# A change to a kernel

A Trainium2 kernel in raw Bass. Each change is traced through the code before it is run; then its result is given, and at the end why.

## The inputs

From the reference program:

~~~python
D_MODEL = 1024
BATCH = 1
SEQ = 256
DEPTH = 1
DEC_BATCH = 8
DEC_SEQ = 8
PAST_LEN = 2048
PAGE_SIZE = 128
MIX_WIDTH = D_MODEL
RET_WIDTH = MIX_WIDTH // 2
RET_HEADS = 4
RET_HEAD_DIM = RET_WIDTH // RET_HEADS
MLSTM_WIDTH = MIX_WIDTH - RET_WIDTH
MLSTM_HEADS = 4
MLSTM_HEAD_DIM = MLSTM_WIDTH // MLSTM_HEADS
CONV_WIDTH = 4
CHUNK = 128
ROPE_BASE = 10000.0
N_EXPERTS = 32
TOP_K = 4
D_FF = D_MODEL
SWIGLU_LIMIT = 7.0
SWIGLU_ALPHA = 1.702
EXPERT_BLOCK = 128
N_MOD = 6
EPS = 1e-6
PROJ_SIZES = (RET_WIDTH, RET_WIDTH, RET_WIDTH, RET_WIDTH, 2 * MLSTM_WIDTH, MLSTM_WIDTH, MLSTM_WIDTH, MLSTM_HEADS, MLSTM_HEADS)
PROJ_COLS = sum(PROJ_SIZES)
kernel_name = 'hybrid_retention_mlstm_moe_step'
_drawn_inputs = setup_inputs
def setup_inputs(seed: int = 0) -> dict:
    key = jax.random.key(seed)
    ks = iter(jax.random.split(key, 32))
    f32 = jnp.float32
    def nrm(shape, scale):
        return jax.random.normal(next(ks), shape, f32) * scale
    return {
        'x_prompt': nrm((BATCH, SEQ, D_MODEL), 1.0),
        'x_sample': nrm((DEC_BATCH, DEC_SEQ, D_MODEL), 1.0),
        'c_prompt': nrm((BATCH, D_MODEL), 1.0),
        'c_sample': nrm((DEC_BATCH, D_MODEL), 1.0),
        'state_ret': nrm((DEPTH, DEC_BATCH, RET_HEADS, RET_HEAD_DIM, RET_HEAD_DIM), 0.5),
        'state_mlstm_c': nrm((DEPTH, DEC_BATCH, MLSTM_HEADS, MLSTM_HEAD_DIM, MLSTM_HEAD_DIM), 0.5),
        'state_mlstm_n': nrm((DEPTH, DEC_BATCH, MLSTM_HEADS, MLSTM_HEAD_DIM), 0.5),
        'state_mlstm_m': nrm((DEPTH, DEC_BATCH, MLSTM_HEADS), 1.0),
        'state_conv': nrm((DEPTH, DEC_BATCH, CONV_WIDTH - 1, 2 * MLSTM_WIDTH), 1.0),
        'w_mod': nrm((DEPTH, D_MODEL, N_MOD * D_MODEL), 0.5 * D_MODEL ** -0.5),
        'b_mod': nrm((DEPTH, N_MOD * D_MODEL), 0.02),
        'g_mix': 1.0 + nrm((DEPTH, D_MODEL), 0.02),
        'g_ffn': 1.0 + nrm((DEPTH, D_MODEL), 0.02),
        'w_in': nrm((DEPTH, D_MODEL, PROJ_COLS), D_MODEL ** -0.5),
        'b_igate': nrm((DEPTH, MLSTM_HEADS), 0.1),
        'b_fgate': jnp.linspace(3.0, 6.0, MLSTM_HEADS, dtype=f32)[None, :] + nrm((DEPTH, MLSTM_HEADS), 0.1),
        'w_conv': nrm((DEPTH, CONV_WIDTH, 2 * MLSTM_WIDTH), CONV_WIDTH ** -0.5),
        'b_conv': nrm((DEPTH, 2 * MLSTM_WIDTH), 0.02),
        'g_ret': 1.0 + nrm((DEPTH, RET_HEADS, RET_HEAD_DIM), 0.02),
        'g_mlstm': 1.0 + nrm((DEPTH, MLSTM_HEADS, MLSTM_HEAD_DIM), 0.02),
        'w_out': nrm((DEPTH, MIX_WIDTH, D_MODEL), MIX_WIDTH ** -0.5),
        'w_router': nrm((DEPTH, D_MODEL, N_EXPERTS), D_MODEL ** -0.5),
        'b_router': nrm((DEPTH, N_EXPERTS), 0.01),
        'w_up': nrm((DEPTH, N_EXPERTS, D_MODEL, 2 * D_FF), D_MODEL ** -0.5),
        'b_up': nrm((DEPTH, N_EXPERTS, 2 * D_FF), 0.02),
        'w_down': nrm((DEPTH, N_EXPERTS, D_FF, D_MODEL), D_FF ** -0.5),
        'b_down': nrm((DEPTH, N_EXPERTS, D_MODEL), 0.02),
        'g_final': 1.0 + nrm((D_MODEL,), 0.02),
    }
def setup_inputs(seed=0):
    import zlib
    import numpy as np
    out = dict(_drawn_inputs(seed))
    spreads = {}
    factors = {'g_ffn': 3.414,
     'g_ret': 7.69,
     'g_mlstm': 8.0,
     'b_router': 5.831,
     'b_up': 8.0,
     'b_down': 33.583,
     'g_final': 9.349}
    for name, (base, spread) in spreads.items():
        noise = np.random.default_rng([zlib.crc32(name.encode()), seed]).standard_normal(out[name].shape)
        drawn = base * np.exp(spread * noise) if base else spread * noise
        out[name] = __import__('jax').numpy.asarray(drawn.astype(out[name].dtype))
    for name, factor in factors.items():
        out[name] = (out[name] * factor).astype(out[name].dtype)
    return out
~~~

## The kernel

This version passes the check below. Parts that the changes do not touch are left out, as marked.

~~~python
import numpy as np
import concourse.bass as bass
from concourse import mybir
from contextlib import ExitStack
D = 1024
KD = D // 128
SEQ, NSEQ, TS = 256, 8, 8
NTOK = SEQ + NSEQ * TS
NT = 3
ROWS = [128, 128, 64]
H = 4
HD = 128
# ... lines 13 to 19 left out
ROUNDS = -(-NTOK // BIG_BLOCK)
# ... lines 21 to 23 left out
def constant_tables():
# ... lines 25 to 27 left out
    t["ident"] = np.eye(128, dtype=f)
    t["ones"] = np.ones((128, 128), f)
    low = i[None, :] <= i[:, None]
    same = (i[:, None] // TS) == (i[None, :] // TS)
# ... lines 32 to 35 left out
    t["maskS"] = sm[:, :64].copy()
    t["maskST"] = np.ascontiguousarray(sm.T)[:, :64].copy()
    t["triS"] = (low & same).T.astype(f)[:, :64].copy()
# ... lines 39 to 43 left out
    pos = np.stack([i, i + 128, PAST + i % TS], 1).astype(f)
# ... lines 45 to 48 left out
    idx = np.stack([i, i, i % TS], 1).astype(f)
    length = np.array([128, 128, TS], f)
    t["qdec"] = np.exp(lg * (idx[:, :, None] + 1)).astype(f).reshape(128, NT * H)
    t["kdec"] = (np.exp(lg * (length[None, :, None] - 1 - idx[:, :, None])) * f(SCALE)).astype(f).reshape(128, NT * H)
    t["seqmask"] = ((i[:, None] // TS) == np.arange(NSEQ)[None, :]).astype(f)
    t["quadmask"] = ((i[:, None] // TS) % 4 == np.arange(4)[None, :]).astype(f)
# ... lines 55 to 59 left out
def gate_selectors():
    s = np.zeros((128, 4, NTOK), np.float32)
    cond = np.concatenate([np.zeros(SEQ, int), 1 + np.arange(NSEQ * TS) // TS])
    for t in range(4):
        s[32 * t + cond, t, np.arange(NTOK)] = 1
    return s.reshape(128, 4 * NTOK)
def build(nc, a):
# ... lines 67 to 72 left out
    with ctx:
        WORDS = 53200
        mem = ctx.enter_context(nc.sbuf_tensor("mem", [128, WORDS], F32))
        psum = ctx.enter_context(nc.psum_tensor("psum", [128, 8, 512], F32))
        def at(off, *shape):
            n = int(np.prod(shape))
            assert off + n <= WORDS, (off, shape)
            v = mem[:, off:off + n]
            if len(shape) == 1:
                return v
            names = "abcd"[:len(shape)]
            return v.rearrange(f"p ({' '.join(names)}) -> p {' '.join(names)}",
                               **{k: s for k, s in zip(names, shape)})
# ... lines 86 to 111 left out
        ident = K("ident")
# ... lines 113 to 125 left out
        m0all = at(take(32), NSEQ, H)
# ... lines 127 to 135 left out
        gate = at(take(NT * 33), NT, 33)
# ... lines 137 to 156 left out
        hT = at(o, KD, NTOK)
        comb = at(o + 1280, 2, H, HD + 1)
        xg = at(o, KD, 128)
        Pg = at(o + 1024, NT, 128); G = at(o + 1408, NTOK)
        o += KD * NTOK
        modr = at(o, 12, 128)
        yd = at(o, 2, 512)
        gateA_p = at(o, D); gateA_s = at(o + D, 512)
# ... lines 165 to 171 stand in the diff
        brow_late = at(o + 1024, 512); modr_late = at(o, 4, 128); nrm = at(o + 512, H, 128); o += 1536
        gateF_p = at(o, D); gateF_s = at(o + D, D)
        xpp = at(o, KD, 3 + SEQ); xps = at(o + KD * (3 + SEQ), KD, NSEQ, 3 + TS)
        o += KD * (3 + SEQ) + KD * NSEQ * (3 + TS)
        o5 = o
        qkT = at(o, KD, NTOK); o += KD * NTOK
        rT = at(o, KD, NTOK); xnT = rT; o += KD * NTOK
        x2 = at(o5, NT, D)
        lgT = at(o5 + 6144, NTOK)
        bias = at(o5 + 3072, 768)
# ... lines 182 to 188 stand in the diff
        vaug = at(o, NT, H, HD + 1); o += NT * H * (HD + 1)
        Wm = at(o, NT, H, 128); o += 1536
        tmpA = at(o, H, 128); wg = at(o, KD, 32); o += 512
        assert o <= WORDS, o
        o = 4 * SLOT
        S0_near = at(o, 2, NSEQ, HD + 1); brow = at(o, 512)
        o += 2 * NSEQ * (HD + 1)
        QM = at(o, 2, NSEQ, 72); QMF = at(o, 2, 576); o += 1152
        vmask0 = at(o, 2, 4, HD); convrow = at(o, D); lgTm = at(o, NTOK); o += 1024
# ... lines 198 to 203 left out
        mlS = at(o, H, NSEQ); o += 32
# ... lines 205 to 207 left out
        def S0(i):
            return S0_near[:, i] if i < 2 else at(2 * SLOT + (i - 2) * NSEQ * (HD + 1), NSEQ, HD + 1)
        SMALL, STORES = 7, 6
        LAST_ORDER = (2, 0, 1)
# ... lines 212 to 219 left out
        def S(name):
            if name not in sems:
                sems[name] = ctx.enter_context(nc.semaphore(name))
            return sems[name]
# ... lines 224 to 254 left out
        def flat(bank0, n):
            return psum[:, bank0:bank0 + -(-n // 512), :].rearrange("p b n -> p (b n)")[:, 0:n]
        def rows_of(t):
            return flat(2 if t < 2 else 6, D)
# ... lines 259 to 301 left out
        def tok(t):
            return slice(128 * t, 128 * t + ROWS[t])
        block = ctx.enter_context(nc.Block())
        @block.sync
        def _(sp):
            sp.dma_start(crow[0:1, :], a["c_prompt"]).then_inc(S("c_in"), 16)
            sp.dma_start(crow[1:9, :], a["c_sample"]).then_inc(S("c_in"), 16)
            sp.dma_start(ident, a["tables"][:, 0:128]).then_inc(S("tables_in"), 16)
# ... lines 310 to 313 left out
            for n in range(NCH):
# ... lines 315 to 318 left out
                if n == 14:
# ... lines 320 to 322 left out
                    rows = a["gate_rows"].rearrange("r (n u c) -> r n u c", n=4, u=4)
                    for u in range(4):
                        sp.dma_start(rows[:, :, u, :], gst[32 * u:32 * u + 32]).then_inc(S("gates_out"), 16)
                    sp.wait_ge(S("gates_out"), 16 * 4)
                    sp.dma_start(gateF_p, a["gate_rows"][0:1, D:2 * D].to_broadcast([128, D])).then_inc(S("gates_in"), 16)
                    sp.dma_start(gateA_p, a["gate_rows"][0:1, 0:D].to_broadcast([128, D])).then_inc(S("gates_in"), 16)
                    sp.dma_start(gateF_s[0:64, :], a["gate_rows"][1:1 + NSEQ, D:2 * D].unsqueeze(1).to_broadcast([NSEQ, TS, D]))                        .then_inc(S("gates_in"), 16)
# ... lines 330 to 332 left out
                if n == 6:
                    sp.dma_start(at(C0 + 128, CW - 128), a["tables"][:, 128:CW]).then_inc(S("more_tables_in"), 16)
                    selectors = a["selectors"].rearrange("p (u t) -> p u t", u=4)
                    sp.dma_start(selS, selectors[:, :, SEQ:NTOK]).then_inc(S("sel_in"), 16)
# ... lines 337 to 342 left out
                    sp.dma_start(m0tok[0:NSEQ * TS, :], a["state_mlstm_m"][0].unsqueeze(1).to_broadcast([NSEQ, TS, H]))\
# ... lines 344 to 361 left out
            def load_last(its):
                for i, c in enumerate(DOWN_ORDER):
                    sp.wait_ge(piece_done[i // 2], its)
# ... lines 365 to 392 left out
            def store_rows():
                for i, t in enumerate(LAST_ORDER):
# ... lines 395 to 397 left out
                    sp.dma_start(dst, x2[0:ROWS[t], t, :]).then_inc(S("y_out"), 16)
# ... lines 399 to 413 left out
        def _(pe):
# ... lines 415 to 449 left out
            def mod_transposed(n):
# ... lines 451 to 453 left out
                pe.transpose(psum[:, q % BANKS, 0:128], modr[:, n, :], ident).then_inc(S("projected"), 1)
# ... lines 455 to 517 left out
            pe.transpose(psum[:, q % BANKS, 0:32], nrow[0:32, :], ident[0:32, 0:32]).then_inc(S("projected"), 1)
# ... lines 519 to 664 left out
            def state_sample(i):
# ... lines 666 to 674 left out
                for u in range(2):
                    rows = slice(32 * u, 32 * u + 32)
# ... lines 677 to 715 left out
            def out_product(t, u, ks=range(KD)):
# ... lines 717 to 720 left out
                for k in ks:
# ... lines 722 to 725 left out
                    for v in range(2):
                        last = pe.matmul(psum[64 * v:64 * v + 64, 6 + u, 0:256], hT[:, k, tok(t)],
# ... lines 728 to 730 left out
            def turn_normed(t):
# ... lines 732 to 735 left out
                for k in range(KD):
                    last = pe.transpose(flat(0, D)[:, 128 * k:128 * k + n], yfin[0:n, t, 128 * k:128 * k + 128],
                                        ident[0:n, 0:n])
                last.then_inc(S("xn2_turned"), 1)
            def route_tile(t):
# ... lines 741 to 743 left out
                for k in range(KD):
                    g = k % 4
                    last = pe.matmul(psum[32 * g:32 * g + 32, 4, tok(t)], wr[:, k, :], hT[:, k, tok(t)],
                                     start=(k < 4), stop=(k >= 4))
                last.then_inc(S("routerT"), 1)
            def turn_logits(t):
# ... lines 750 to 753 left out
                pe.matmul(psum[0:n, 5, 32 * t:32 * t + 32], lgT[:, tok(t)], K("fold"), start=True, stop=True)\
                    .then_inc(S("logits"), 1)
            def turn_rows(t):
# ... lines 757 to 762 left out
                for k in range(KD):
                    last = pe.transpose(rows_of(t)[0:ROWS[t], 128 * k:128 * k + 128], hT[:, k, tok(t)], ident)
# ... lines 765 to 792 left out
            pe.transpose(psum[0:32, 2, 0:128], nT[:, 1, :], ident)
            pe.transpose(psum[0:4, 2, 128:256], Cst[:, 1, :, HD], ident).then_inc(S("n_rows"), 1)
            pe.wait_ge(S("late_copied"), 4)
            for j in range(4):
                last = pe.transpose(psum[:, 3, 128 * j:128 * j + 128], modr_late[:, j, :], ident)
# ... lines 798 to 828 left out
            def gather_first():
# ... lines 830 to 834 left out
                for part in range(3):
                    for t in range(NT):
                        pe.wait_ge(S(f"part{part}"), t + 1)
                        for k in range(KD):
                            last = pe.matmul(psum[:, 4 + k // 4, 128 * (k % 4):128 * (k % 4) + 128],
                                             h2p[:, part, t, dealt(k)], P[:, t, :],
                                             start=False, stop=(part == 2 and t == NT - 1 and k % 4 == 3))
                last.then_inc(S("gathered"), 1)
            def gather(i, count, turned, e=None):
                def products(slots):
                    pe.wait_ge(S("P_ready"), i + 1)
                    for k in range(KD):
                        for part in range(3):
                            for t in range(NT):
                                last = pe.matmul(psum[:, 4 + k // 4, 128 * (k % 4):128 * (k % 4) + slots],
                                                 h2p[:, part, t, dealt(k)], P[:, t, 0:slots],
                                                 start=(part == 0 and t == 0), stop=(part == 2 and t == NT - 1))
# ... lines 852 to 865 left out
            def up_products(slots, weights):
                if slots in (32, 96):
                    w = weights.rearrange("p (l n) -> p l n", l=2)
                    return [(psum[32 * q:32 * q + 32, g, :], slice(32 * g, 32 * g + 32), w[:, :, 256 * q:256 * q + 256])
                            for g in range(slots // 32) for q in range(4)]
                if slots == 64:
                    return [(psum[64 * q:64 * q + 64, lin, :], slice(0, 64),
                             weights[:, D * lin + 512 * q:D * lin + 512 * q + 512])
                            for lin in range(2) for q in range(2)]
                return [(psum[:, b, :], slice(0, 128), weights[:, 512 * b:512 * b + 512]) for b in range(4)]
# ... lines 876 to 889 left out
            def turn_activations(it, slots):
                pe.wait_ge(S("act_ready"), it + 1)
                for j in range(KD * slots // 128):
                    last = pe.transpose(flat(4, D)[:, 128 * j:128 * j + 128],
                                        gt_.rearrange("p u (w i h) -> p u w h i", w=2, h=2)[:, j // 4, j // 2 % 2, j % 2, :],
                                        ident)
                last.then_inc(S("act_turned"), 1)
            def down(it, slots, end=False, acts=actT):
                first = 4 if end else 6
                def place(c, *shape):
                    return last_slot(DOWN_ORDER.index(c), *shape) if end else down_slot(c, *shape)
                home = 0 if end else UP
# ... lines 902 to 905 left out
                for u in range(2):
                    pe.matmul(psum[0:slots, first + u, :], bsel_down[:, 0:slots],
                              bparts[:, 2 * D + 512 * u:2 * D + 512 * u + 512], start=True, stop=False)
                last = [None] * DOWN
                for j in range(pieces):
                    for u in range(2):
                        for q in range(tiles):
# ... lines 913 to 919 left out
                            if last[c] is None:
                                if end:
                                    pe.wait_ge(S(f"last{c}_in"), 16)
                                else:
                                    pe.wait_ge(piece_in[UP + c], 16 * (it + 2))
                            last[c] = pe.matmul(psum[slots * q:slots * q + slots, first + u, :], turned,
                                                place(c, 2, D)[:, piece % 2, 512 * u:512 * u + 512],
                                                start=(j == 0 and q > 0), stop=(j == pieces - 1))
# ... lines 928 to 936 stand in the diff
                for t in range(NT):
                    rows = ROWS[t]
                    last = pe.transpose(psum[:, bank, tok(t)], Pg[0:rows, t, :], ident[0:rows, 0:rows])
                last.then_inc(S("Pg_turned"), 1)
            def expert(e):
                with pe.If(e >= BEHIND):
                    by_size(pe, count_two_back(e), lambda slots: down(e - 2, slots))
                with pe.Else():
# ... lines 945 to 950 left out
                with pe.If(e >= BEHIND):
                    pe.wait_ge(S("y_copied"), e + 1)
# ... lines 953 to 969 left out
            def expert_later(r, e, it, count_before):
# ... lines 971 to 973 left out
                pe.wait_ge(S("y_copied"), it + 1)
                pe.wait_ge(S("gate_ready"), it + 1)
                pe.wait_ge(S("lin_clipped"), it + 1)
                scatter(it, 0)
                scatter(it, 1)
                pe.wait_ge(S("xg_ready"), ig + 2)
                turn_activations(it, SIZES[3])
                pe.wait_ge(S("added"), 3 * it + 1 + CLEARED)
                turn_weights(it, 2)
                scatter(it, 2)
                by_size(pe, count_before, lambda slots: down(it - 1, slots))
# ... lines 985 to 1015 stand in the diff
            gather_first()
            pe.wait_ge(S("counts_ready"), 1)
            def count_two_back(e):
                return pe.value_load(counts_shifted[0:1, bass.ds(e, 1)], min_val=0, max_val=NTOK)
            def count_at(i):
                where = slice(i, i + 1) if isinstance(i, int) else bass.ds(i, 1)
                return pe.value_load(counts_i[0:1, where], min_val=0, max_val=NTOK)
            with pe.Fori(0, NE) as e:
                expert(e)
            by_size(pe, count_at(NE - 1), lambda slots: down(NE - 2, slots))
            most = pe.value_load(counts_i[0:1, NE + 2:NE + 3], min_val=0, max_val=NTOK)
# ... lines 1027 to 1036 left out
        def _(act):
# ... lines 1038 to 1050 left out
            def evac(name, pairs):
                act.wait_ge(S("projected"), Q[name] + 1)
                for dst, src in pairs[:-1]:
                    act.copy(dst, src)
                act.copy(*pairs[-1]).then_inc(S("evacuated"), 1)
# ... lines 1056 to 1072 left out
            def evac_input(k):
                evac(f"xnT{k}", [(xnT[:, k, :], psum[:, bq(f"xnT{k}"), 0:NTOK])])
# ... lines 1075 to 1102 left out
            for n in range(4, 16):
# ... lines 1104 to 1106 left out
                elif name.startswith("mqk"):
                    for m in range(4):
                        k = 4 * int(name[3:]) + m
                        p = psum[:, bq(f"{name}_{m}"), :]
                        evac(f"{name}_{m}", [(xpp[:, k, 3:], p[:, 0:SEQ]),
                                             (xps[:, k, :, 3:], p[:, SEQ:NTOK].rearrange("p (b t) -> p b t", b=NSEQ))])
# ... lines 1113 to 1143 left out
                if name == "mqk1":
                    evac("gates", [(lgTm, psum[:, bq("gates"), 0:NTOK])])
# ... lines 1146 to 1156 left out
                if name == "rv":
                    for h in range(2 * H):
                        evac(f"rT{h}", [(rT[:, h, :], psum[:, bq(f"rT{h}"), 0:NTOK])])
# ... lines 1160 to 1171 left out
            def late_rows(j):
                act.wait_ge(S("late_rows"), j + 1)
                act.copy(modr_late[:, j, :], psum[:, j % 2, 0:128]).then_inc(S("late_copied"), 1)
# ... lines 1175 to 1182 left out
            act.copy(comb[:, 1].rearrange("p (a h) e -> p a h e", a=2), pair_view(2, HD + 1)).then_inc(S("combined"), 1)
            act.wait_ge(S("state_done"), 2)
            act.wait_ge(S("gates_in"), 16 * GATES_IN)
            act.copy(Cst[:, 1].rearrange("p (a h) e -> p a h e", a=2), pair_view(6, HD + 1)).then_inc(S("carried"), 1)
# ... lines 1187 to 1189 left out
            act.dma_start(a["m_s"][0], gt["mt"][TS - 1:64:TS, 2, :]).then_inc(S("state_out"), 16)
# ... lines 1191 to 1196 left out
            act.dma_start(x2[:, 0:2, :], a["x_prompt"][0].rearrange("(t p) d -> p t d", p=128)).then_inc(S("x_in"), 16)
            act.dma_start(x2[0:64, 2, :], a["x_sample"].rearrange("b t d -> (b t) d")).then_inc(S("x_in"), 16)
            def take_mixed(k):
                act.wait_ge(S("proj2"), k + 1)
                act.activation(hT[:, k, :], psum[:, TURN_BANKS[k], 0:NTOK], ACT.Copy, scale=parT[:, k, 31:32])\
# ... lines 1202 to 1205 left out
            act.copy(tmpB[0:32, 0, :], psum[0:32, 2, 0:128])
            act.copy(tmpB[0:4, 1, :], psum[0:4, 2, 128:256]).then_inc(S("n_copied"), 1)
            act.wait_ge(S("late_turned"), 1)
            act.copy(modT[:, 24:40, :], psum[:, 3, :].rearrange("p (t c) -> p t c", t=16)[:, :, 0:9])\
# ... lines 1210 to 1215 left out
            def square_half(t, u):
# ... lines 1217 to 1219 left out
                act.activation(li[0:ROWS[t], u, :], x2[0:ROWS[t], t, 512 * u:512 * u + 512], ACT.Square,
                               accum_out=ss[0:ROWS[t], 3 + i:4 + i]).then_inc(S("squares"), 1)
            def copy_logits(t):
                act.wait_ge(S("routerT"), t + 1)
                act.copy(lgT[:, tok(t)], psum[:, 4, tok(t)]).then_inc(S("lgT_ready"), 1)
            def take_part(t, part):
                n = ROWS[t]
                if part == 0:
                    act.wait_ge(S("h2_rows"), t + 1)
                    src = rows_of(t)[0:n]
                else:
                    act.wait_ge(S(f"rest{part - 1}"), t + 1)
                    src = yfin[0:n, t, :]
                act.copy(h2p[0:n, part, t, :], src).then_inc(S(f"part{part}"), 1)
# ... lines 1234 to 1253 left out
            def copy_gathered(i, count):
                def copy(slots):
                    act.wait_ge(S("gathered"), i + 1)
                    act.copy(xg[:, :, 0:slots], flat(4, D).rearrange("p (k s) -> p k s", k=KD)[:, :, 0:slots])\
                       .then_inc(S("xg_ready"), 1)
                if count is None:
                    copy(128)
                    return
                with act.If(count <= 64):
                    copy(64)
                with act.Else():
                    copy(128)
            def sigmoid(it, slots):
                n = 8 * slots
                act.wait_ge(S("gate_ready"), it + 1)
                act.activation(sg.rearrange("p u n -> p (u n)")[:, 0:n], gt_.rearrange("p u n -> p (u n)")[:, 0:n],
                               ACT.Sigmoid, scale=1.702).then_inc(S("sig_ready"), 1)
            def copy_turned(it, slots, dst, behind_down=False):
                n = 8 * slots
                src = flat(4, n)
# ... lines 1274 to 1276 left out
                if slots == 96:
# ... lines 1278 to 1280 left out
                    act.copy(by_piece[:, 0], by_turn[:, 0])
                    act.copy(by_piece[:, 1], by_turn[:, 1]).then_inc(S("actT_ready"), 1)
                    return
                act.copy(dst.rearrange("p j s -> p (j s)")[:, 0:n], src).then_inc(S("actT_ready"), 1)
            def copy_weights(it):
                act.wait_ge(S("Pg_turned"), it + 1)
                act.wait_ge(S("scattered"), 3 * it + 3)
                act.copy(G, psum[:, 2, 0:NTOK]).then_inc(S("G_ready"), 1)
# ... lines 1289 to 1291 left out
            def expert(r, e, it, count, count_next):
# ... lines 1293 to 1295 left out
                act.copy(yd.rearrange("p u n -> p (u n)"), flat(6, D)).then_inc(S("y_copied"), 1)
# ... lines 1297 to 1299 left out
            def expert_usual_end(count):
# ... lines 1301 to 1303 left out
                copy_weights(NE - 1)
                by_size(act, count, lambda slots: copy_turned(NE - 1, slots, actT_last))
                down_before(NE - 1)
                act.copy(yd.rearrange("p u n -> p (u n)"), flat(6, D)).then_inc(S("y_copied"), 1)
            def last_expert(its):
                act.wait_ge(S("Pg_turned"), its + 1)
                act.copy(G_last, psum[:, 1, 0:NTOK]).then_inc(S("G_ready"), 1)
                act.dma_start(gfin.rearrange("p u n -> p (u n)"), a["g_final"].partition_broadcast(128))\
                    .then_inc(S("gfin_in"), 16)
# ... lines 1313 to 1320 stand in the diff
                    act.activation(actT.rearrange("p j s -> p (j s)")[0:ROWS[t], :], x2[0:ROWS[t], t, :], ACT.Square,
                                   accum_out=ss[0:ROWS[t], t:t + 1]).then_inc(S("squares"), 1)
            act.wait_ge(S("P_zero"), 1)
            act.wait_ge(S("yd_zero"), 1)
            act.nop().then_inc(S("G_ready"), 1)
            act.nop().then_inc(S("actT_ready"), 1)
            act.nop().then_inc(S("y_copied"), 1)
            copy_gathered(0, None)
            act.wait_ge(S("counts_ready"), 1)
            def count_at(i):
                where = slice(i, i + 1) if isinstance(i, int) else bass.ds(i, 1)
                return act.value_load(counts_i[0:1, where], min_val=0, max_val=NTOK)
# ... lines 1333 to 1336 left out
            act.nop().then_inc(S("y_copied"), 1)
            with act.Fori(1, NE - 1) as e:
                expert(0, e, e, count_at(e + 1), count_at(e + 2))
            most = act.value_load(counts_i[0:1, NE + 2:NE + 3], min_val=0, max_val=NTOK)
# ... lines 1341 to 1354 left out
        def _(pool):
# ... lines 1356 to 1367 left out
            def rstd(out, src, scale):
                step(pool.tensor_scalar(out, src, scale, EPS, ALU.mult, ALU.add))
# ... lines 1370 to 1373 left out
            for k in range(KD):
                last = pool.tensor_copy(xps[:, k, :, 0:3], parT[:, k, 7:31].rearrange("p (b j) -> p b j", b=NSEQ))
# ... lines 1376 to 1378 left out
            pool.tensor_copy(cbuf[:, :, 0:3], xpp[:, :, SEQ:SEQ + 3])
            for k in range(KD):
                last = pool.tensor_copy(cbuf[:, k, 3:27].rearrange("p (b j) -> p b j", b=NSEQ), xps[:, k, :, TS:TS + 3])
# ... lines 1382 to 1385 left out
            def mask_queries(i):
                q = (qkT if i >= H else rT)[:, i % H, SEQ:NTOK].rearrange("p (b t) -> p b t", b=NSEQ)
                pool.tensor_copy(QM[:, i % 2, :, 0:TS], q).then_inc(S("qmask_ready"), 1)
# ... lines 1389 to 1428 left out
            def split_bias(part):
                step(pool.tensor_copy(bias_parts[:, part, :], bias))
                first = (0, 64, 96)[part]
                if part < 2:
                    step(pool.tensor_tensor(bias, bias, bias_parts[:, part, :], ALU.subtract))
                for q in range(4):
                    pool.dma_start(bparts[first:first + NE, 768 * q:768 * q + 768],
                                   bias_parts[32 * q:32 * q + 32, part, :]).then_inc(S("bparts_in"), 16)
            def row_rstd(t):
# ... lines 1438 to 1440 left out
                step(pool.tensor_scalar(r, ss[0:n, 3 + 2 * t:4 + 2 * t], ss[0:n, 4 + 2 * t:5 + 2 * t], 1.0 / D,
                                        ALU.add, ALU.mult))
                step(pool.tensor_scalar(r, r, EPS, None, ALU.add))
                pool.tensor_tensor(r, r, halves[0:n, 0:1], ALU.pow).then_inc(S("rstd_ready"), 1)
                pool.wait_ge(S("rstd_ready"), 2 + t)
            for t in range(NT):
                row_rstd(t)
                for part in ((0, 1), (2,), ())[t]:
                    split_bias(part)
            pool.wait_ge(S("h2_rows"), NT)
            pool.memset(G, 0.0)
            pool.wait_ge(S("residual"), 6)
            pool.memset(yd, 0.0).then_inc(S("yd_zero"), 1)
# ... lines 1454 to 1472 left out
            most = pool.value_load(counts_i[0:1, NE + 2:NE + 3], min_val=0, max_val=NTOK)
            def final_rstd():
                for i, t in enumerate(LAST_ORDER):
# ... lines 1476 to 1486 left out
        def _(dve):
# ... lines 1488 to 1493 left out
            def modulate():
                step(STT(coefA, modT[:, 8:16, :], 1.0, parT[:, :, 5:6].to_broadcast([128, KD, 9]), ALU.add, ALU.mult))
                def seqs(v):
                    return v[:, :, SEQ:NTOK].rearrange("p k (b t) -> p k b t", b=NSEQ)
                def cols(v):
                    return v.unsqueeze(3).to_broadcast([128, KD, NSEQ, TS])
                step(TT(seqs(hT), seqs(xnT), cols(coefA[:, :, 1:9]), ALU.mult))
                shift = cols(modT[:, 0:8, 1:9])
                for k in range(KD):
                    TT(seqs(hT)[:, k], seqs(hT)[:, k], shift[:, k], ALU.add)
                    TSC(hT[:, k, 0:SEQ], xnT[:, k, 0:SEQ], coefA[:, k, 0:1], modT[:, k, 0:1], ALU.mult, ALU.add)\
# ... lines 1505 to 1509 left out
            for j in range(4):
                for k in range(KD):
                    wj = parT[:, k, j:j + 1]
                    outs = (qkT[:, k, 0:SEQ], qkT[:, k, SEQ:NTOK].rearrange("p (b t) -> p b t", b=NSEQ))
                    ins = (xpp[:, k, j:j + SEQ], xps[:, k, :, j:j + TS])
                    for y, x in zip(outs, ins):
                        if j == 0:
                            last = TSC(y, x, wj, parT[:, k, 4:5], ALU.mult, ALU.add)
                        else:
                            last = STT(y, x, wj, y, ALU.mult, ALU.add)
# ... lines 1520 to 1550 left out
            TSC(gt["fabs"], gt["fabs"], 1.0, None, ALU.add).then_inc(S("fabs_ready"), 1)
# ... lines 1552 to 1626 left out
            def carry(g, heads=range(H)):
# ... lines 1628 to 1642 left out
                def carry_samples():
                    for h in heads:
                        i = kind * H + h
                        dve.wait_ge(S("stateS_done"), i + 1)
                        first = 6 * (1 - i % 2)
# ... lines 1648 to 1662 left out
            def combine(g):
# ... lines 1664 to 1670 left out
                else:
# ... lines 1672 to 1675 left out
                    TT(cv, cv, pair_view(2, n, w), ALU.add).then_inc(S("combined"), 1)
# ... lines 1677 to 1743 left out
            step(STT(coefF, modT[:, 32:40, :], 1.0, parT[:, :, 6:7].to_broadcast([128, KD, 9]), ALU.add, ALU.mult))
            step(dve.memset(pos, 0.0))
            dve.wait_ge(S("x_in"), 64)
            def residual(t, u):
# ... lines 1748 to 1750 left out
                xs, gated = x2[0:n, t, cols], yfin[0:n, t, cols]
                if t < 2:
                    step(TT(gated, psum[0:n, 6 + u, :], gateA_p[:, cols], ALU.mult))
                else:
                    for v in range(2):
                        last = TT(gated[:, 256 * v:256 * v + 256], psum[64 * v:64 * v + 64, 6 + u, 0:256],
                                  gateA_s[64 * v:64 * v + 64, 256 * u:256 * u + 256], ALU.mult)
                    step(last)
                TT(xs, xs, gated, ALU.add).then_inc(S("residual"), 1)
            def normalise(t):
                n = ROWS[t]
                dve.wait_ge(S("rstd_ready"), 2 + t)
                TSC(yfin[0:n, t, :], x2[0:n, t, :], rs[0:n, t:t + 1], None, ALU.mult).then_inc(S("xn2_ready"), 1)
            def modulate_tile(t):
                dve.wait_ge(S("xn2_turned"), t + 1)
                src = flat(0, D).rearrange("p (k s) -> p k s", k=KD)
                if t < 2:
                    for k in range(KD):
                        last = TSC(hT[:, k, tok(t)], src[:, k, :], coefF[:, k, 0:1], modT[:, 24 + k, 0:1],
                                   ALU.mult, ALU.add)
                    last.then_inc(S("h2_ready"), 1)
                    return
                def seqs(v):
                    return v.rearrange("p k (b t) -> p k b t", b=NSEQ)
                def cols(v):
                    return v.unsqueeze(3).to_broadcast([128, KD, NSEQ, TS])
                dst = seqs(hT[:, :, SEQ:NTOK])
                step(TT(dst, seqs(src[:, :, 0:64]), cols(coefF[:, :, 1:9]), ALU.mult))
                TT(dst, dst, cols(modT[:, 24:32, 1:9]), ALU.add).then_inc(S("h2_ready"), 1)
            def leave_rest(t, part):
                n = ROWS[t]
                dve.wait_ge(S(f"part{part}"), t + 1)
                rest = yfin[0:n, t, :]
                if part == 0:
# ... lines 1785 to 1787 left out
            def choose(t):
                n = ROWS[t]
                dve.wait_ge(S("logits"), t + 1)
                TT(logit[0:n, t, :], psum[0:n, 5, 32 * t:32 * t + 32], brout[0:n, :], ALU.add)\
# ... lines 1792 to 1802 left out
                for k in range(4):
                    if k == 0:
                        last = TSC(route[0:n, t, :], K("eidx")[0:n, :], idxf[0:n, t, 0:1], None, ALU.is_equal)
                    else:
                        last = STT(route[0:n, t, :], K("eidx")[0:n, :], idxf[0:n, t, k:k + 1], route[0:n, t, :],
                                   ALU.is_equal, ALU.add)
# ... lines 1809 to 1847 left out
            def weighted(r, e, slots, turned):
                if turned is not None:
                    dve.wait_ge(S("Pg_turned"), turned)
                first = r * 128 if isinstance(r, int) else None
                sl = K("slots")[:, bass.ds(r * 128, 128)] if first is None else K("slots")[:, first:first + slots]
                for t in range(NT):
                    n = ROWS[t]
                    last = TSC(Pg[0:n, t, :].rearrange("p (q s) -> p q s", s=slots),
                               sl[0:n, :].unsqueeze(1).to_broadcast([n, 128 // slots, slots]),
                               pos[0:n, t, bass.ds(e, 1)], gate[0:n, t, bass.ds(e, 1)], ALU.is_equal, ALU.mult)
                last.then_inc(S("Pg_ready"), 1)
            def weights(r, e, count, turned=None):
                by_size(dve, count, lambda slots: weighted(r, e, 128 if slots == 96 else slots, turned))
            def swiglu(it, slots):
                n = 8 * slots
                g_, s_, l_ = (v.rearrange("p u n -> p (u n)")[:, 0:n] for v in (gt_, sg, li))
                gate_in = flat(0, n)
                lin_in = psum[:, 0, 256:512] if slots == 32 else flat(slots // 64, n)
# ... lines 1866 to 1874 left out
                STT(l_, l_, 1.0, g_, ALU.add, ALU.mult).then_inc(S("lin_gated"), 1)
# ... lines 1876 to 1878 left out
            def expert(r, e, it, before, count, count_before):
                one_hot(r, e + 1, r * (NE + 1) + e + 1)
                weights(*before, count_before, it)
# ... lines 1882 to 1889 left out
                dve.wait_ge(S("added"), 3 * it + 3 + CLEARED)
            def no_addition():
                for t in range(NT):
                    dve.nop().then_inc(S("added"), 1)
            def add_scattered(it):
                for t in range(NT):
                    dve.wait_ge(S("scattered"), 3 * it + t + 1)
                    v = acc[:, t, :] if t < 2 else acc[:, 2, 0:512]
                    src = flat((2, 0, 3)[t], D if t < 2 else 512)
# ... lines 1899 to 1920 stand in the diff
                    last = TT(acc[0:64, 2, cols], psum[64 * u:64 * u + 64, 0, :], gateF_s[0:64, cols], ALU.mult)
                finish_step(last)
# ... lines 1923 to 1929 stand in the diff
                    dve.wait_ge(S("rstd3"), i + 1)
                    STT(x2[0:n, t, :], x2[0:n, t, :], rs[0:n, t:t + 1], gfin.rearrange("p u n -> p (u n)")[0:n, :],
                        ALU.mult, ALU.mult).then_inc(S("y_final"), 1)
                add_last(0)
                dve.wait_ge(S("gfin_in"), 16)
                scale(0)
                add_last(1)
                scale(1)
# ... lines 1938 to 1949 left out
            for t in range(NT):
# ... lines 1951 to 1954 left out
                step(TSC(gate[0:n, t, 0:NE], pexp[0:n, t, :], nmax[0:n, t:t + 1], None, ALU.mult))
            for part in range(3):
                dve.wait_ge(S(f"part{part}"), NT)
            dve.memset(acc, 0.0).then_inc(S("acc_zero"), 1)
            dve.wait_ge(S("acc_zero"), 1)
            def count_at(i):
                where = slice(i, i + 1) if isinstance(i, int) else bass.ds(i, 1)
                return dve.value_load(counts_i[0:1, where], min_val=0, max_val=NTOK)
            one_hot(0, 1, 1)
            count = count_at(1)
            weights(0, 0, count)
# ... lines 1966 to 1969 left out
            most = dve.value_load(counts_i[0:1, NE + 2:NE + 3], min_val=0, max_val=NTOK)
            with dve.If(most <= BIG_BLOCK):
                weights(0, NE - 1, count_at(NE))
                finish(NE)
            with dve.Else():
# ... lines 1975 to 1979 left out
                weights(ROUNDS - 1, NE - 1, None)
                finish(NE * ROUNDS)
_OUTS = [("y_prompt", (1, SEQ, D)), ("y_sample", (NSEQ, TS, D)),
         ("ret_p", (1, 1, H, HD, HD)), ("c_p", (1, 1, H, HD, HD)), ("n_p", (1, 1, H, HD)), ("m_p", (1, 1, H)),
         ("conv_p", (1, 1, 3, D)),
         ("ret_s", (1, NSEQ, H, HD, HD)), ("c_s", (1, NSEQ, H, HD, HD)), ("n_s", (1, NSEQ, H, HD)),
         ("m_s", (1, NSEQ, H)), ("conv_s", (1, NSEQ, 3, D))]
def kernel(**inputs):
# ... lines 1988 to 2013 left out
    aps["gate_rows"] = nc.dram_tensor("gate_rows", (32, 2 * D), mybir.dt.float32, kind="Internal").ap()
# ... lines 2015 to 2017 left out
~~~

## The check

Each version is built for the chip and then run in the instruction-level simulator with its race detector on. The run must end, and the outputs must be finite and agree with the reference within bounds. A version can fail by a data race, a semaphore race, a deadlock, NaN or inf, wrong values, a read of memory that it has not written, or a refusal by the build. The simulator fills memory that was never written with NaN and refuses most reads of bytes that still belong to an earlier tile.

## Change 1, to the kernel above

~~~diff
--- before.py
+++ after.py
@@ -165,7 +165,7 @@
         o += 1536
         modT = at(o, 48, 9); o += 432
         rk = at(o, NT, 512); rv = at(o + 1536, NT, 512); yfin = at(o, NT, D); prow = at(o + 1536, D)
-        acc = yfin; o += 3072
+        acc = yfin; sumT_p = at(o, KD, SEQ); sumT_s = at(o + KD * SEQ, KD, NSEQ * TS); o += 3072
         mo = at(o, NT, 512); rg = at(o + 1536, NT, 512); xin = at(o, NT, D)
         h2p = at_bf(o, 3, NT, D); o += 3072
         rq = at(o, NT, 512); crow = at(o, D)
@@ -182,7 +182,7 @@
         bias_parts = at_bf(o5 + 3840, 3, 768)
         gt_ = at(o5 + 3072, 2, 512); sg = at(o5 + 4096, 2, 512); li = at(o5 + 5120, 2, 512)
         actT = at(o5 + 6144, KD, 128); bparts = at_bf(o5 + 7168, 3 * D)
-        gfin = li; yd_gated = sg; yd_last_gated = gt_
+        gfin = li
         yd_last = at(2 * SLOT, 2, 512); G_last = at(2 * SLOT + D, NTOK)
         actT_last = at(2 * SLOT + 2 * D, KD, 128)
         assert o5 + 7168 + 1536 <= WORDS, o5 + 8704
@@ -928,9 +928,11 @@
                 for c in range(DOWN):
                     last[c].then_inc(piece_done[home + c], 1)
             def scatter(it, t):
-                for u in range(2):
-                    out = psum[:, (2, 0)[t] + u, :] if t < 2 else psum[64 * u:64 * u + 64, 3, :]
-                    last = pe.matmul(out, G[:, tok(t)], yd[:, u, :], start=True, stop=True)
+                for k in range(4 * t, 4 * t + 4) if t < 2 else range(KD):
+                    out = flat((2, 0)[t], D)[:, 256 * (k % 4):256 * (k % 4) + 256] if t < 2 else \
+                        psum[:, 3, 64 * k:64 * k + 64]
+                    last = pe.matmul(out, yd[:, k // 4, 128 * (k % 4):128 * (k % 4) + 128],
+                                     G[:, 0:SEQ] if t < 2 else G[:, SEQ:NTOK], start=True, stop=True)
                 last.then_inc(S("scattered"), 1)
             def turn_weights(n, bank):
                 pe.wait_ge(S("Pg_ready"), n + 1)
@@ -985,31 +987,41 @@
             def last_expert(its, count, acts):
                 pe.wait_ge(S("G_ready"), its + 1)
                 pe.wait_ge(S("added"), 3 * its + CLEARED)
+                def turn_sum(t):
+                    for k in range(KD):
+                        if t < 2:
+                            out = flat((2, 6)[t], D)[:, 128 * k:128 * k + 128]
+                            part = sumT_p[:, k, tok(t)]
+                        else:
+                            out = psum[64 * (k // 4):64 * (k // 4) + 64, 0, 128 * (k % 4):128 * (k % 4) + 128]
+                            part = sumT_s[:, k, :]
+                        pe.matmul(out, part, ident, start=(k % 4 == 0), stop=False)
+                def samples(weights, u, rows, end):
+                    return pe.matmul(psum[64 * u:64 * u + 64, 0, :], weights[:, tok(2)], rows[:, u, :],
+                                     start=False, stop=end)
+                def prompt(t, weights, rows, end):
+                    for u in range(2):
+                        last = pe.matmul(psum[:, (2, 6)[t] + u, :], weights[:, tok(t)], rows[:, u, :],
+                                         start=False, stop=end)
+                    return last
                 turn_weights(its, 1)
+                turn_sum(2)
+                turn_sum(0)
                 by_size(pe, count, lambda slots: down(its - 1, slots, True, acts))
                 pe.wait_ge(S("G_ready"), its + 1)
                 pe.wait_ge(S("y_copied"), its + 1)
-                def samples(weights, rows, first):
-                    for u in range(2):
-                        if not first:
-                            pe.wait_ge(S("y_copied"), its + 2 + u)
-                        last = pe.matmul(psum[64 * u:64 * u + 64, 0, :], weights[:, tok(2)], rows[:, u, :],
-                                         start=first, stop=not first)
-                    return last
-                def prompt(t, weights, rows, first):
-                    for u in range(2):
-                        last = pe.matmul(psum[:, (2, 6)[t] + u, :], weights[:, tok(t)], rows[:, u, :],
-                                         start=first, stop=not first)
-                    return last
-                samples(G, yd, True)
-                pe.wait_ge(S("y_gated"), 2)
-                prompt(0, G, yd_gated, True)
+                for u in range(2):
+                    samples(G, u, yd, False)
+                prompt(0, G, yd, False)
                 pe.wait_ge(S("G_ready"), its + 2)
-                samples(G_last, yd_last, False).then_inc(S("last_scattered"), 1)
-                pe.wait_ge(S("y_gated"), 4)
-                prompt(0, G_last, yd_last_gated, False).then_inc(S("last_scattered"), 1)
-                prompt(1, G, yd_gated, True)
-                prompt(1, G_last, yd_last_gated, False).then_inc(S("last_scattered"), 1)
+                pe.wait_ge(S("y_copied"), its + 2)
+                samples(G_last, 0, yd_last, True)
+                pe.wait_ge(S("y_half_copied"), 1)
+                samples(G_last, 1, yd_last, True).then_inc(S("last_scattered"), 1)
+                prompt(0, G_last, yd_last, True).then_inc(S("last_scattered"), 1)
+                turn_sum(1)
+                prompt(1, G, yd, False)
+                prompt(1, G_last, yd_last, True).then_inc(S("last_scattered"), 1)
             pe.nop().then_inc(S("bsel_down_ready"), 1)
             for c in range(DOWN):
                 pe.nop().then_inc(piece_in[UP + c], 16)
@@ -1313,8 +1325,6 @@
                 for c in range(DOWN):
                     act.wait_ge(piece_done[c], its + 1)
                 act.copy(yd_last[:, 0, :], psum[:, 4, :]).then_inc(S("y_copied"), 1)
-                act.wait_ge(S("y_gated"), 3)
-                act.copy(yd_last[:, 1, :], psum[:, 5, :]).then_inc(S("y_copied"), 1)
                 for i, t in enumerate(LAST_ORDER):
                     act.wait_ge(S("x3_ready"), i + 1)
                     act.wait_ge(S("squares"), 9 + i)
@@ -1899,22 +1909,9 @@
                     TT(v, v, src, ALU.add).then_inc(S("added"), 1)
             def finish(its):
                 finish_step = chained(dve, "finish_step")
-                finish_step(dve.tensor_copy(acc[0:64, 2, 512:D], acc[64:128, 2, 0:512]))
-                for t in LAST_ORDER:
-                    n = ROWS[t]
-                    gate = gateF_p if t < 2 else gateF_s[0:64]
-                    finish_step(TT(acc[0:n, t, :], acc[0:n, t, :], gate, ALU.mult))
-                    finish_step(TT(x2[0:n, t, :], x2[0:n, t, :], acc[0:n, t, :], ALU.add))
-                    if t == 0:
-                        dve.wait_ge(S("y_copied"), its + 1)
-                        for u in range(2):
-                            TT(yd_gated[:, u, :], yd[:, u, :], gateF_p[:, 512 * u:512 * u + 512], ALU.mult)\
-                                .then_inc(S("y_gated"), 1)
                 for c in range(DOWN):
                     dve.wait_ge(piece_done[c], its + 1)
-                TT(yd_last_gated[:, 1, :], psum[:, 5, :], gateF_p[:, 512:D], ALU.mult).then_inc(S("y_gated"), 1)
-                dve.wait_ge(S("y_copied"), its + 2)
-                TT(yd_last_gated[:, 0, :], yd_last[:, 0, :], gateF_p[:, 0:512], ALU.mult).then_inc(S("y_gated"), 1)
+                dve.tensor_copy(yd_last[:, 1, :], psum[:, 5, :]).then_inc(S("y_half_copied"), 1)
                 dve.wait_ge(S("last_scattered"), 1)
                 for u in range(2):
                     cols = slice(512 * u, 512 * u + 512)
@@ -1923,7 +1920,8 @@
                 TT(x2[0:64, 2, :], x2[0:64, 2, :], acc[0:64, 2, :], ALU.add).then_inc(S("x3_ready"), 1)
                 def add_last(t):
                     dve.wait_ge(S("last_scattered"), 2 + t)
-                    TT(x2[:, t, :], x2[:, t, :], flat((2, 6)[t], D), ALU.add).then_inc(S("x3_ready"), 1)
+                    finish_step(TT(acc[:, t, :], flat((2, 6)[t], D), gateF_p, ALU.mult))
+                    TT(x2[:, t, :], x2[:, t, :], acc[:, t, :], ALU.add).then_inc(S("x3_ready"), 1)
                 def scale(i):
                     t = LAST_ORDER[i]
                     n = ROWS[t]
~~~

### Trace

1. The hunks, in order.
 - Layout: `sumT_p` (8 × 256 words) and `sumT_s` (8 × 64 words) are laid at the same `o` as `yfin`/`acc`.
 - `yd_gated` and `yd_last_gated` go; `gfin = li` stays.
 - `scatter`: operands swapped, so the sums are kept with the model dimension on partitions; banks 2–3, 0–1 and 3; semaphore `scattered`.
 - `last_expert` on PE: new `turn_sum`, transposing the sums back by matmuls with `ident` into banks 0, 2–3 and 6–7; `samples` and `prompt` accumulate on top; `y_gated` waits go, `y_half_copied` is added.
 - ACT: the `y_gated` wait and the copy of `yd_last[:, 1, :]` go.
 - DVE `finish`: the early gate and residual work goes; it copies bank 5 to `yd_last[:, 1, :]`.
 - `add_last`: multiplies by `gateF_p` into `acc[:, t, :]`, then adds to `x2`.

2. Layout. `acc = yfin`, which is `at(o, NT, D)`, so `acc[:, t, :]` is words 1024t to 1024t+1023 from `o`. `sumT_p[:, k, :]` is words 256k to 256k+255, so k = 0..3 fill `acc[:, 0, :]` and k = 4..7 fill `acc[:, 1, :]`. `sumT_s` is words 2048 to 2559, which is `acc[:, 2, 0:512]`. No space is added.

3. Does `scatter` still match `add_scattered`? For t = 0, k runs 0..3 and the outputs are columns 0, 256, 512 and 768 of `flat(2, D)`. Each is [128, 256] from `yd[:, k // 4, ...]` (128 columns) and `G[:, 0:SEQ]`. For t = 1, k runs 4..7 into `flat(0, D)`. For t = 2, eight blocks of 64 columns fill bank 3. The adder takes `flat((2, 0, 3)[t], D if t < 2 else 512)` into `acc[:, t, :]` or `acc[:, 2, 0:512]`, exactly the words from step 2. Each matmul stays inside one bank. Several `start=True` share a bank, but each is a complete group, and `first_mm` clears bits, not data, so the neighbours keep their values.

4. `scatter(it, 0)` now reads G for all prompt tokens, not one tile. G is written by one copy, and that copy waits `S("scattered"), 3 * it + 3`, so all readers of the old G have finished before it is replaced.

5. Is the sum complete when `turn_sum` first reads it? PE waits `S("added"), 3 * its + CLEARED`. In the loop DVE ends with `dve.wait_ge(S("added"), 3 * it + 3 + CLEARED)`; at it = its − 1 that is the same number. All adds have therefore completed. Banks 0 and 3 have also been read by then. Bank 2 was later used for G's transposes, and `S("G_ready"), its + 1` puts the ACT copy out of bank 2 before `turn_sum(0)`.

6. Written bits in `turn_sum`. For t = 2, k = 0 has `start` true on partitions 0–63 of bank 0 and clears the bits of those two quadrants; k = 1..3 find clear bits and overwrite; k = 4 does the same on partitions 64–127. For t = 0, k = 0 clears bank 2 and k = 4 clears bank 3. Later `samples` and `prompt` matmuls have `start=False` and find bits set, so they add. This agrees with the Trainium skill's PSUM page: a matmul without `first_mm` overwrites where the bit is clear and adds where it is set. `down` in between uses banks 4 and 5 (`first = 4 if end`), so the open groups survive it. Shapes: `sumT_p[:, k, tok(t)]` is [128, 128] and `sumT_s[:, k, :]` is [128, 64]; both yield tokens on partitions, with d = 128k in the right columns.

7. The half of `yd_last` moved to DVE. DVE waits every `piece_done[c]` at its + 1, then copies bank 5 and increments `y_half_copied`; PE waits for 1 before using u = 1. ACT copies bank 4 and increments `y_copied` to its + 2, which PE waits for before u = 0. Banks 4 and 5 differ, so the two readers do not collide. Nothing in this chain waits back on PE's later work, so no cycle appears. The removed `y_gated` waits have no printed consumer left.

8. DVE writes to `acc[:, 2]` after `last_scattered` 1. `turn_sum(2)` read `sumT_s` earlier on PE. Matmuls complete in program order on TensorE, so the increment on `samples(G_last, 1, yd_last, True)` covers those reads. That overlap closes.

9. Does the same hold for `acc[:, 0, :]`? PE's tail is:
 `prompt(0, G_last, yd_last, True).then_inc(S("last_scattered"), 1)`
 `turn_sum(1)`
 `prompt(1, G, yd, False)`
 `prompt(1, G_last, yd_last, True).then_inc(S("last_scattered"), 1)`.
 The value reaches 2 at the end of prompt(0), before `turn_sum(1)`. In `turn_sum(1)`, `part = sumT_p[:, k, tok(1)]` reads words 256k+128 to 256k+255 for k = 0..7. For k = 0..3 these are words 128–255, 384–511, 640–767 and 896–1023, all inside `acc[:, 0, :]`.

10. DVE's `add_last(0)` waits `S("last_scattered"), 2 + t`, that is 2, and then runs `finish_step(TT(acc[:, t, :], flat((2, 6)[t], D), gateF_p, ALU.mult))` with t = 0. It writes words 0–1023 on all 128 partitions. The value 2 is met when prompt(0) completes, while `turn_sum(1)` has yet to read those words. The earlier DVE waits do not help: `last_scattered` 1 is lower still, and `gfin_in` comes after `add_last(0)`. No printed line makes DVE wait for `turn_sum(1)`. Engines are ordered only through semaphores, as the Trainium skill's architecture page says. This is a write against an unordered read of the same SBUF bytes.

11. Could the order hold anyway through data? DVE reads banks 2–3, while `turn_sum(1)` writes banks 6–7; nothing links them. If DVE overtook, prompt tokens 128–255 would receive gated values of tile 0 for d < 512. For `add_last(1)`, the wait is 3, after all PE reads, so `acc[:, 1, :]` is safe.

12. Remaining places. Banks 6–7 at `turn_sum(1)`: the ACT copy out of them into `yd` precedes `y_copied` its + 1, which PE has waited for. `add_last` reads one PSUM tensor and one SBUF tensor, which is legal. `gfin` in `li` is untouched by the change.

13. Weighing. Layout, accumulation bits, banks and the moved copy all trace clean. The reuse of `acc[:, 0, :]` as DVE scratch while half of `sumT_p` is still owed to `turn_sum(1)` is unordered on every schedule, because the increment to 2 sits in front of those reads. The expected failure is a data race in SBUF between PE's reads in `turn_sum(1)` and DVE's write in `add_last(0)`; wrong values would only follow from it.

Verdict before the run: it fails with a data race (chance of passing: 4 in 100).

### Result

The version failed with a data race.

~~~text
RaceCondition: Single-core race (core 0)
WRITE(mem) without proper synchronization with prior op READ(mem) which is PE instruction #6118, but this WRITE is only synchronized with PE instructions through #6117.
Prior Instruction I-2874 :  PE Matmult out=[dt.float32@psum_set+3072:[[4096, 128], [1, 128]]] in=[dt.float32@mem_set+24576:[[53200, 128], [1, 128]], dt.float32@mem_set+34113:[[53200, 128], [1, 128]]] start_tensor_calc=True stop_tensor_calc=False tile_size=(128, 128) tile_position=(0, 0) 
Current Instruction I-6056 : DVE TensorTensor wait:S[last_scattered]>=2 out=[dt.float32@mem_set+33985:[[53200, 128], [1, 1024]]] in=[dt.float32@psum_set+1024:[[4096, 128], [1, 1024]], dt.float32@mem_set+41665:[[53200, 128], [1, 1024]]] op=AluOpType.mult  update:S[finish_step]++1
~~~

## Trying a fix

Steps 9 and 10 found it: the DVE write at 33985 is `acc[:, 0, :]`, and PE #6118 reads 34113, 128 words on, in `turn_sum(1)`. `last_scattered` 2 covers PE only through #6117. The increment must follow these reads; swapping two PE lines supplies that without new space.

~~~diff
--- before.py
+++ after.py
@@ -1019,6 +1019,6 @@
                 pe.wait_ge(S("y_half_copied"), 1)
                 samples(G_last, 1, yd_last, True).then_inc(S("last_scattered"), 1)
+                turn_sum(1)
                 prompt(0, G_last, yd_last, True).then_inc(S("last_scattered"), 1)
-                turn_sum(1)
                 prompt(1, G, yd, False)
                 prompt(1, G_last, yd_last, True).then_inc(S("last_scattered"), 1)
~~~

Matmuls complete in program order, so `last_scattered` 2 now covers every read of `sumT_p` before `add_last(0)` writes `acc[:, 0, :]`. Counts and space stay as they were. Banks 6 and 7 are already free, since PE has waited for `y_copied`, and the groups in banks 2 and 3 are untouched by writes to 6 and 7. The remaining risk is a later fault in the tail that the stop hid, perhaps in the final values; it looks small. Chance of passing: 91 in 100.

The patched version passed the check.

The run confirms that the swap removes the race; the patched version was not run on a chip. The patch cures the fault, as `last_scattered` 2 now follows the reads. "The increment must follow these reads" holds for a wait at 2 with `acc[:, 0, :]` as the scratch; a wait for 3 in `add_last(0)`, or a free buffer, would also do. It gives up the overlap of `add_last(0)` with `turn_sum(1)`. `turn_sum(1)` could also stand after `prompt(0, G, yd, False)`.

## Why change 1 failed

The deciding rule follows from the Trainium skill's architecture page: engines run in parallel and meet only through semaphores, so a completion increment covers nothing that its engine issues later. Before the change `add_last(0)` wrote only `x2`, and the printed PE reads of the words of `acc` came much earlier, as `yfin` in `turn_normed`. A chip has the same gap: DVE could replace sums before PE reads them. Whether PE usually wins was not run.

The trace in hindsight. The forecast was right. Steps 9 and 10 decided it, and the message names the first of step 9's four ranges. The `added` values in step 5 agree: 3(its − 1) + 3 = 3·its.

The failing run settles the pair and the value of the wait. It does not separately test the bits in step 6; the patched version, which keeps them, passed with values within bounds. The wrong values in step 11 were not run.

To carry over. When one engine overwrites words that another engine reads, under whatever name, list the reader's earlier reads that come after the last of its completion increments (on a matmul, say, not on a trailing nop) that the writer's waits cover, directly or through a third engine, and check that none falls in the words overwritten.
